# A change to a kernel

A Trainium2 kernel in raw Bass. Each change is traced through the code before it is run; then its result is given, and at the end why.

## The inputs

From the reference program:

~~~python
D_MODEL = 1024
BATCH = 1
SEQ = 512
DEPTH = 1
GRID_W = 64
CTX_LEN = 256
MLA_HEADS = 8
QK_NOPE = 64
QK_ROPE = 32
QK_DIM = QK_NOPE + QK_ROPE
V_DIM = 64
Q_LORA = 384
KV_LORA = 256
ROPE_THETA = 10000.0
Q_BLOCK = 128
F_GROUPS = 4
F_GROUP_DIM = 128
D_F = F_GROUPS * F_GROUP_DIM
OFF_Q = 0
OFF_KV = OFF_Q + Q_LORA
OFF_KPE = OFF_KV + KV_LORA
OFF_F = OFF_KPE + QK_ROPE
OFF_GA = OFF_F + D_F
OFF_GB = OFF_GA + D_MODEL
N_IN = OFF_GB + D_MODEL
N_EXPERTS = 16
D_EXPERT = 512
CAPACITY_FACTOR = 2
EPS = 1e-6
LRU_HEADS = 16
LRU_HEAD_DIM = 64
D_LRU = LRU_HEADS * LRU_HEAD_DIM
SC_GROUPS = 8
SC_GROUP_DIM = 64
D_SC = SC_GROUPS * SC_GROUP_DIM
D_MIX = D_LRU + D_SC
D_IN = 2 * D_LRU + 3 * D_SC
LRU_CONV_WIDTH = 4
SC_CONV_WIDTH = 3
RG_C = 8.0
D_FF = 3 * D_MODEL
FFN_CONV_WIDTH = 3
_drawn_inputs = setup_inputs
def setup_inputs(seed=0):
    out = dict(first_inputs(seed))
    for name, value in second_inputs(seed + 1).items():
        if name != "x":
            out[name + "_2"] = value
    return out
def setup_inputs(seed=0):
    import zlib
    import numpy as np
    out = dict(_drawn_inputs(seed))
    spreads = {}
    factors = {'ctx': 5.746,
     'c_ctx': 4.001,
     'b_mod': 3.425,
     'norm1_g': 8.0,
     'q_a_norm_g': 8.0,
     'kv_a_norm_g': 8.0,
     'w_q_up': 3.367,
     'q_norm_g': 8.0,
     'k_norm_g': 8.0,
     'norm2_g': 7.982,
     'norm1_g_2': 3.651,
     'lru_ba_2': 64.0,
     'lru_bx_2': 64.0,
     'norm2_g_2': 22.408,
     'final_g_2': 7.484,
     'lru_conv_b_2': 8.0}
    for name, (base, spread) in spreads.items():
        noise = np.random.default_rng([zlib.crc32(name.encode()), seed]).standard_normal(out[name].shape)
        drawn = base * np.exp(spread * noise) if base else spread * noise
        out[name] = __import__('jax').numpy.asarray(drawn.astype(out[name].dtype))
    for name, factor in factors.items():
        out[name] = (out[name] * factor).astype(out[name].dtype)
    return out
~~~

## The kernel

This version passes the check below. Parts that the changes do not touch are left out, as marked.

~~~python
import concourse.bass as bass
from concourse import mybir
from contextlib import ExitStack
F32 = mybir.dt.float32
F32R = mybir.dt.float32r
I32 = mybir.dt.int32
U32 = mybir.dt.uint32
ALU = mybir.AluOpType
ACT = mybir.ActivationFunctionType
AX = mybir.AxisListType
P = 128
T = 512
TC = 256
TK = T + TC
D = 1024
KD = D // P
EPS = 1e-6
H = 8
QK = 96
# ... lines 20 to 22 left out
QL = 384 // P
KL = 256 // P
NF = 512 // P
TT = T // P
# ... lines 27 to 37 left out
CH = 2048
NRAW = 4
NHL = 3
NEX = 17
EX_CHUNKS = 12
SECTIONS = [("s1", 19, True), ("mod_b", 16, False), ("wo", 2, True), ("w_out", 4, True),
# ... lines 44 to 51 stand in the diff
def cq_block(j, k):
    return S1_QKV + k // 4 * 32 * B + (j * 4 + k % 4) * B
# ... lines 54 to 71 left out
        self.at = {}
    def add(self, *name):
        assert name not in self.at, name
        self.at[name] = len(self.at)
# ... lines 76 to 79 left out
class Plan:
    def __init__(self):
        self.tiles = Order()
        self.bank, self.freed, self.prev = [], [], []
# ... lines 84 to 92 left out
    def add(self, *name, by="dve", raw=(), split=(), bank=None):
        t = len(self.tiles)
        self.tiles.add(*name)
        b = self.banks[(t - self.start) % self.nb] if bank is None else bank
        self.bank.append(b)
        if isinstance(by, str):
            self.counts[by] += 1
            by = (by, self.counts[by])
        self.freed.append(by)
        self.prev.append(self.owner.get(b))
        self.owner[b] = t
        for c in raw:
            self.last_user["raw", c] = t
        for c in split:
            self.last_user["split", c] = t
    def freed_count(self, t):
        return self.freed[t][1]
def section_start(name, split_only):
    n = 0
    for s, k, split in SECTIONS:
        if s == name:
# ... lines 114 to 120 stand in the diff
        nonlocal ns, nr
        out.append((split, ns if split else nr))
        ns, nr = ns + split, nr + (not split)
    for name, k, split in SECTIONS:
# ... lines 125 to 132 left out
CHUNKS = raw_chunks()
RAW_OF_RAW = [n for n, (s, _) in enumerate(CHUNKS) if not s]
RAW_OF_SPLIT = [n for n, (s, _) in enumerate(CHUNKS) if s]
# ... lines 136 to 141 stand in the diff
EX_SLOT = EX_W[2:] + [10, 11, 12, 13, 15, 16, 14] + EX_RAW + EX_W[:2]
EX_FIRST = [11, 12, 13, 14, 15, 16, 0, 1, 2, 3, 4, 5, 6, 7]
# ... lines 144 to 147 left out
def blocks(base, first, count, width=B):
    return range(base + first // CH, base + (first + count * width - 1) // CH + 1)
def split_steps():
# ... lines 151 to 159 left out
    for j in range(KL):
# ... lines 161 to 172 stand in the diff
        o.add("q", h)
# ... lines 174 to 192 left out
SPLITS = split_steps()
# ... lines 194 to 212 left out
def make_plan():
    p = Plan()
    s1 = SPLIT0["s1"]
# ... lines 216 to 233 left out
    for g in range(NF):
        p.add("f", g, by=("lo_done", SPLITS["f", g] + 1), split=blocks(s1, S1_F + g * 8 * B, 8 if g < NF - 1 else 12))
# ... lines 236 to 248 stand in the diff
                  split=[c for k in range(QL) for c in blocks(s1, q_block(half, k), 1, QW)])
    p.phase(6)
    for j in range(KD):
# ... lines 252 to 261 stand in the diff
        p.add("v", t, by="act", split=blocks(s1, S1_V, 8), bank=6 + t % 2)
# ... lines 263 to 265 left out
        p.add("qT", h, by=("lo_done", SPLITS["q", h] + 1), bank=5)
# ... lines 267 to 281 stand in the diff
            if k == SUMS_AFTER and h >= 2 and h % 2 == 0:
# ... lines 283 to 298 left out
    for t, half in X_TOK[:2]:
        p.add("x_tok", t, half, by="act")
    p.add("aff_t", bank=7)
    for t, half in X_TOK[2:]:
# ... lines 303 to 336 left out
        for half in range(2):
# ... lines 338 to 374 left out
PLAN = make_plan()
TILE = PLAN.tiles
LAST = PLAN.last_user
NSPLIT = len(RAW_OF_SPLIT)
def split_due(c):
# ... lines 380 to 385 stand in the diff
        due.append(TILE["combine", PAIRS - 1, KD - 1] + 1)
    if SPLIT0["wo"] <= c < SPLIT0["w_in_2"]:
        due.append(TILE["sT", min(1 + 2 * (c - SPLIT0["wo"]), H - 1), 5])
# ... lines 389 to 393 left out
def build(nc, stream, cols_d, x_d, ctx_d, router_d, wab_d, rope_t_d, dftc_d, ident_d, iota_d, c_rows_d, xt_d, out):
    with ExitStack() as ctx:
        base = 16512
        def at(name, kb, shape, dt=F32):
            return nc.alloc_sbuf_tensor_at(name, shape, dt, offset=base + int(kb * 1024))
        def sem(name):
            return ctx.enter_context(nc.semaphore(name))
        raw = at("raw", 0, [P, NRAW, CH])
# ... lines 402 to 404 left out
        R = 80
# ... lines 406 to 414 left out
        def part(off, n):
# ... lines 416 to 442 left out
        ckv_hi = at("ckv_hi", R + 92, [P, KL, TK], F32R)
# ... lines 444 to 451 stand in the diff
        w_kpe = at("w_kpe", R + 107, [P, KD, 2, ROPE], F32R)
        rope_t = at("rope_t", R + 111.75, [P, 2 * TT + 4, ROPE])
        rope_k = at("rope_k", R + 115, [P, 2 * TT, ROPE])
        k_raw = at("k_raw", R + 116, [P, KT, ROPE])
# ... lines 456 to 467 stand in the diff
        sqs_k = at("sqs_k", R + 108, [P, 2, T])
# ... lines 469 to 476 left out
        q_lo = [at("q_lo0", R + 20, [QK + 1, T], F32R), at("q_lo1", R + 102, [QK + 1, T], F32R)]
        k_hi = [at("k_hi0", R + 22, [QK + 1, TK], F32R), at("k_hi1", R + 86, [QK + 1, TK], F32R)]
        k_lo = [at("k_lo0", R + 25, [QK + 1, TK], F32R), at("k_lo1", R + 89, [QK + 1, TK], F32R)]
# ... lines 480 to 557 left out
        raw_full = [sem(f"raw_full{i}") for i in range(NRAW)]
# ... lines 559 to 564 left out
        w_lo_done = sem("w_lo_done")
# ... lines 566 to 568 left out
        tile_full = sem("tile_full")
        freed_act = sem("freed_act")
        freed_dve = sem("freed_dve")
        hi_done = sem("hi_done")
        lo_done = sem("lo_done")
# ... lines 574 to 591 left out
        rows_copied = sem("rows_copied")
        cols_done = sem("cols_done")
        pre_done = sem("pre_done")
        act_seq = sem("act_seq")
# ... lines 596 to 602 stand in the diff
        ksq_done = sem("ksq_done")
        ksum_done = sem("ksum_done")
        ktok_done = sem("ktok_done")
        mx_done = sem("mx_done")
        o_full = sem("o_full")
        v_done = sem("v_done")
        resid_done = sem("resid_done")
# ... lines 610 to 613 left out
        ids_done = sem("ids_done")
# ... lines 615 to 620 left out
        logit_max = sem("logit_max")
# ... lines 622 to 628 left out
        act_done = sem("act_done")
        act_t_done = sem("act_t_done")
        conv_done = sem("conv_done")
# ... lines 632 to 650 left out
        lru_i_done = sem("lru_i_done")
# ... lines 652 to 658 stand in the diff
        block = ctx.enter_context(nc.Block())
        def col(name, j=0, n=1):
            return cols[:, COLS[name] + j:COLS[name] + j + n]
        def bank(*name):
            return psum[:, PLAN.bank[TILE[name]], :]
        s1_kpe = SPLIT0["s1"] + S1_KPE // CH, S1_KPE % CH
        def full(eng, *name):
            eng.wait_ge(tile_full, TILE[name] + 1)
        @block.sync
        def _(sp):
            sp.dma_start(cols[:], cols_d).then_inc(cols_in, 16)
            def load(n, slot):
                sp.dma_start(raw[:, slot, :], stream[n, :, :]).then_inc(raw_full[slot], 16)
# ... lines 672 to 693 left out
            def refill(n):
                split, k = CHUNKS[n - NRAW]
# ... lines 696 to 708 left out
                    sp.wait_ge(tile_full, LAST["split", LAST_SPLIT - NHL + (i - NRAW) // 2] + 1)
# ... lines 710 to 739 left out
        def _(pool):
# ... lines 741 to 750 left out
            def lo(c, slot, raw_slot):
                pool.wait_ge(w_hi_done, c + 1)
                if LAST_SPLIT <= c < LAST_SPLIT + NHL:
                    pool.wait_ge(ex_used, last_in(4 + NHL + slot) + 1)
                if c == LAST_SPLIT + 1:
                    pool.wait_ge(lo_done, SPLITS["g", KD - 1] + 1)
                    w = slice(0, CH // 2)
                    nc.gpsimd.tensor_tensor(w_lo[:, slot, w], raw[:, raw_slot, w], w_hi[:, slot, w].bitcast(F32),
                                            ALU.subtract).then_inc(w_lo_half, 1)
                    w = slice(CH // 2, CH)
                    nc.gpsimd.tensor_tensor(w_lo[:, slot, w], raw[:, raw_slot, w], w_hi[:, slot, w].bitcast(F32),
                                            ALU.subtract).then_inc(w_lo_done, 1)
                    return
                w = slice(0, CH // 2)
                nc.gpsimd.tensor_tensor(w_lo[:, slot, w], raw[:, raw_slot, w], w_hi[:, slot, w].bitcast(F32), ALU.subtract)
                w = slice(CH // 2, CH)
                nc.gpsimd.tensor_tensor(w_lo[:, slot, w], raw[:, raw_slot, w], w_hi[:, slot, w].bitcast(F32),
                                        ALU.subtract).then_inc(w_lo_done, 1)
            def gather_tokens():
                pool.wait_ge(xt_in, 16 * len(X_TOK))
                for i in range(PAIRS):
# ... lines 772 to 774 left out
                    nc.gpsimd.indirect_dma_start(
                        out=xg[:, i % 2, :], out_offset=None, in_=xt_d,
                        in_offset=bass.IndirectOffsetOnAxis(ap=ids[:, i:i + 1], axis=0)).then_inc(gathered[i % 2], 16)
            def add_probs(h):
                if h >= 2:
                    pool.wait_ge(tile_full, TILE["sums", h // 2 - 1] + 1)
                acc = psums[h % 2]
                for k in range(1, KT if h < H - 1 else KT - 1):
                    pool.wait_ge(freed_act, PLAN.freed_count(TILE["sT", h, k]))
# ... lines 784 to 787 left out
            for c in range(1, NSPLIT):
                if SPLIT0["wo"] <= c <= SPLIT0["wo"] + NHL:
                    add_probs(2 * (c - SPLIT0["wo"]))
                    add_probs(2 * (c - SPLIT0["wo"]) + 1)
                    if c > SPLIT0["wo"]:
                        pool.wait_ge(att_done, c - SPLIT0["wo"])
# ... lines 794 to 799 stand in the diff
            seen = [0]
            def open_tile(*name):
                t = TILE[name]
                prev = PLAN.prev[t]
                if prev is not None:
                    pe.wait_ge(freeing[PLAN.freed[prev][0]], PLAN.freed_count(prev))
                return psum[:, PLAN.bank[t], :]
            def weights(base, off, width):
                c, o = base + off // CH, off % CH
                assert o + width <= CH
                if c == 0 and seen[0] == 0 and o + width <= CH // 2:
                    if o == 0:
                        pe.wait_ge(w_lo_first, 1)
                    return w_hi[:, 0, o:o + width], w_lo[:, 0, o:o + width]
                if c == LAST_SPLIT + 1 and o + width <= CH // 2:
                    if o == 0:
                        pe.wait_ge(w_lo_half, 1)
                elif c + 1 > seen[0]:
                    pe.wait_ge(w_lo_done, c + 1)
                    seen[0] = c + 1
                return w_hi[:, c % NHL, o:o + width], w_lo[:, c % NHL, o:o + width]
            def mm3(o, w, x, start, stop):
                mm(o, w[0], x[0], start=start, stop=False)
                mm(o, w[0], x[1], start=False, stop=False)
                return mm(o, w[1], x[0], start=False, stop=stop)
            def done(ins):
                ins.then_inc(tile_full, 1)
# ... lines 827 to 831 left out
                o = open_tile("rows", g)
# ... lines 833 to 955 left out
            def latent_columns(k):
# ... lines 957 to 959 left out
                for t in range(2 * k, min(2 * k + 2, TT + KT)):
                    src, at_ = (sq_q, t) if t < TT else (sq_kv, t - TT)
# ... lines 962 to 968 left out
            pe.wait_ge(freed_act, PLAN.freed_count(TILE["kpe", 1]))
# ... lines 970 to 973 left out
            open_tile("ssq_c")
# ... lines 975 to 1000 stand in the diff
                    tok = slice(t * P, t * P + P)
                    for k in range(QL):
                        last = mm3(o[:, 0:QW], (cq_hi[:, k, tok], cq_lo[:, k, tok]), weights(s1, q_block(half, k), QW),
                                   k == 0, k == QL - 1)
                    done(last)
            for j in range(KD):
# ... lines 1007 to 1023 stand in the diff
                    last = mm3(o, (ckv_hi[:, k, tok], ckv_lo[:, k, tok]), weights(s1, off + k * T, T),
# ... lines 1025 to 1027 left out
                token_rows(open_tile("uk", t), t, S1_K)
            for t in range(KT):
                token_rows(open_tile("v", t), t, S1_V)
            def head_t(h):
                for s in range(2):
                    o = open_tile("kT", h, s)
                    for i, t in enumerate(range(0, TT) if s == 0 else range(TT, KT)):
                        pe.wait_ge(ktok_done, t + 1)
# ... lines 1036 to 1038 left out
                pe.wait_ge(qtok_done, (h // HH + 1) * TT)
# ... lines 1040 to 1043 left out
            def max_tile(h, q, s):
                b = h % 2
                o = open_tile("mx", h, q, s)
                pe.wait_ge(hi_done, SPLITS["q", h] + 1)
                done(mm(o[:, 0:KH], q_hi[b][0:QK, q * P:(q + 1) * P], k_hi[b][0:QK, s * KH:(s + 1) * KH],
                        start=True, stop=True))
            def max_pair(h, q):
                for s in range(2):
                    max_tile(h, q, s)
            def max_row(h):
                o = open_tile("mx_row", h)
                pe.wait_ge(mx_done, h + 1)
# ... lines 1056 to 1069 stand in the diff
                for s in range(2):
                    last = mm(psum[s * VD:s * VD + VD, 6 + h % 2, :], v[:, k + s, h * VD:h * VD + VD], probs[k + s][:],
# ... lines 1072 to 1074 left out
            def prob_sums(j):
# ... lines 1076 to 1078 left out
                if tail:
# ... lines 1080 to 1082 left out
                    done(mm(o[VD:P, :], ones[:, 0:VD], psums[1][:], start=False, stop=True))
                    return
# ... lines 1085 to 1091 stand in the diff
                    o = open_tile("sT", h, k)
                    if k == 0:
                        pe.wait_ge(lo_done, SPLITS["q", h] + 1)
                        pe.wait_ge(freed_act, PLAN.freed_count(TILE["mx_row", h]))
                    tok = slice(k * P, k * P + P)
# ... lines 1097 to 1451 left out
            def token_tile(n):
# ... lines 1453 to 1463 left out
                for k in range(4):
                    w, tok, j = slice(k * P, (k + 1) * P), slice(t * P, (t + 1) * P), half * 4 + k
# ... lines 1466 to 1470 left out
            def half_columns(s):
                tok = slice(s * FH, s * FH + FH)
# ... lines 1473 to 1492 left out
        def _(act):
            A = nc.scalar.activation
            nsplit = [0]
            def split_weights(t):
                while 0 < nsplit[0] < NSPLIT and SPLIT_DUE[nsplit[0]] <= t:
                    c = nsplit[0]
                    n = RAW_OF_SPLIT[c]
# ... lines 1500 to 1505 stand in the diff
                    nsplit[0] += 1
            def take(*name):
                split_weights(TILE[name])
                full(act, *name)
                return bank(*name)
            def hi(dst, src, **kw):
                A(dst, src, ACT.Identity if "bias" in kw else ACT.Copy, **kw).then_inc(hi_done, 1)
# ... lines 1513 to 1557 left out
            def square(dst, src):
                A(dst, src, ACT.Square).then_inc(sq_done, 1)
# ... lines 1560 to 1569 left out
            A(k_rows[:, 0:T], take("kpe", 0)[0:2 * ROPE, :], ACT.Copy).then_inc(freed_act, 1)
# ... lines 1571 to 1574 left out
            A(k_rows[:, T:TK], take("kpe", 1)[0:2 * ROPE, 0:TC], ACT.Copy).then_inc(freed_act, 1)
            for g in range(NF):
                hi(f_hi[:, g, :], take("f", g))
# ... lines 1578 to 1598 stand in the diff
                for t in range(TT):
# ... lines 1600 to 1604 left out
            for j in range(KD):
                A(ga[:, j, :], take("ga", j), ACT.Sigmoid).then_inc(freed_act, 1)
# ... lines 1607 to 1614 stand in the diff
                    act.wait_ge(ksum_done, t - 1)
                A(sqs_k[:, t % 2, :], o, ACT.Square).then_inc(ksq_done, 1)
            for t in range(KT):
                A(v[:, t, :], take("v", t), ACT.Copy, scale=rcol[:, TT + t:TT + t + 1]).then_inc(freed_act, 1)
# ... lines 1619 to 1627 left out
            def max_row(h):
                A(q_hi[h % 2][QK:QK + 1, :], take("mx_row", h)[0:1, :], ACT.Copy, scale=-1.0).then_inc(freed_act, 1)
            def output(h):
                act.wait_ge(o_full, h + 1)
                r0 = (h % 2) * VD
                A(att[r0:r0 + VD, h // 2, :], psum[VD - r0:2 * VD - r0, 6 + h % 2, :], ACT.Copy).then_inc(o_raw, 1)
            def output_sums(j):
# ... lines 1635 to 1637 left out
                A(rs_first[:], o[:, 0:FH], ACT.Copy)
# ... lines 1639 to 1646 stand in the diff
                if h + 1 < H:
                    for part in range(3):
                        head_hi(h + 1, part)
                for k in range(KT):
# ... lines 1651 to 1653 left out
                    A(probs[k][:], o, ACT.Exp, scale=QK ** -0.5).then_inc(freed_act, 1)
# ... lines 1655 to 1674 left out
            def residual_squares(names, buf, base, slots=2, part=None, acc=None):
                for j in range(KD):
# ... lines 1677 to 1681 left out
                    if acc is None:
                        dst = buf[:, j, :]
# ... lines 1684 to 1861 left out
        def _(dve):
            V = nc.vector
            n = [0]
            def link(ins):
                n[0] += 1
                ins.then_inc(dve_seq, 1)
                dve.wait_ge(dve_seq, n[0])
            def pre_(ins):
                ins.then_inc(pre_done, 1)
            def lo(dst, src, hi_part, *name):
                dve.wait_ge(hi_done, SPLITS[name] + 1)
                return V.tensor_tensor(dst, src, hi_part.bitcast(F32), ALU.subtract)
            def take(*name):
                full(dve, *name)
                return bank(*name)
# ... lines 1877 to 1909 left out
            def norm(count, mk_pre, mk_lo, first=0):
# ... lines 1911 to 1915 left out
            def mk0(src, a, r, w):
                def f(j):
# ... lines 1918 to 1921 left out
                    dst = first_pre if w == "h" and j == 0 else pre[:, j % 2, 0:src.shape[2]]
# ... lines 1923 to 1925 left out
            def lo0(dst, hi_t, i, w, width):
                def f(j):
                    dve.wait_ge(hi_done, SPLITS[w, j] + 1)
                    src = first_pre if w == "h" and j == 0 else pre[:, j % 2, 0:width]
# ... lines 1930 to 1942 left out
            inverse_norms(take("ssq_cc"), 2, [(0, 2, 1.0 / D)])
# ... lines 1944 to 1949 stand in the diff
                                       op1=ALU.subtract).then_inc(lo_done, 1)
            sums = [0]
            def latent_sum(dst, src, squares):
                dve.wait_ge(sq_done, 5 + squares)
                V.tensor_tensor(dst, dst, src, ALU.add).then_inc(latent_sums, 1)
# ... lines 1955 to 1963 left out
            dve.wait_ge(hi_done, SPLITS["ckv_c", KL - 1] + 1)
# ... lines 1965 to 1976 left out
            def rotary_keys():
# ... lines 1978 to 1987 left out
                src, sin = view(k_raw[:, 0:TT, :]), view(rope_k[:, TT:2 * TT, :])
# ... lines 1989 to 1997 left out
            evac_lo(f_lo[:, 2, :], f_hi[:, 2, :], "f", 2)
            inverse_norms(take("ssq_c"), 10, [(0, 4, 1.0 / (QL * P)), (4, 6, 1.0 / (KL * P))])
# ... lines 2000 to 2020 stand in the diff
                for t in range(TT):
# ... lines 2022 to 2036 left out
            def q_rows(half):
                if half == 1:
                    full(dve, "uq", 1, TT - 1)
                for t in range(TT):
# ... lines 2041 to 2043 left out
                    dst = q_tok[half][:, t, :, :]
                    sin = rope_t[:, TT + t, :].rearrange("p (a f c) -> p a f c", a=2, f=2)
# ... lines 2046 to 2054 left out
                    V.tensor_tensor(dst[:, :, NOPE:QK], dst[:, :, NOPE:QK], r.to_broadcast([P, HH, ROPE]), ALU.mult)\
                        .then_inc(qtok_done, 1)
            for half in range(2):
# ... lines 2058 to 2080 stand in the diff
            link(V.tensor_scalar(ks_v[:], ks_v[:], 1.0 / QK, EPS, ALU.mult, ALU.add))
# ... lines 2082 to 2085 left out
            for t in range(KT):
                r = r_k[:, t, :].unsqueeze(2)
                V.tensor_tensor(k_tok[t][:, :, 0:NOPE], bank("uk", t).rearrange("p (h d) -> p h d", h=H),
                                r_nope[:, t, :].unsqueeze(2).to_broadcast([P, H, NOPE]), ALU.mult)
                V.tensor_tensor(k_tok[t][:, :, NOPE:QK], kr_tok[:, t, :].unsqueeze(1).to_broadcast([P, H, ROPE]),
                                r.to_broadcast([P, H, ROPE]), ALU.mult).then_inc(ktok_done, 1)
            full(dve, "v", KT - 1)
            V.memset(q_lo[1][QK:QK + 1, :].bitcast(F32), 0.0).then_inc(v_done, 1)
            def head_part(name, dst, hi_, tile, w, g):
                dve.wait_ge(hi_done, SPLITS[name] + 1)
                V.scalar_tensor_tensor(out=dst[0:QK, w], in0=bank(*tile)[0:QK, 0:w.stop - w.start],
                                       scalar=cols[0:QK, COLS[g]:COLS[g] + 1], in1=hi_[0:QK, w].bitcast(F32),
                                       op0=ALU.mult, op1=ALU.subtract).then_inc(lo_done, 1)
# ... lines 2099 to 2221 left out
            V.tensor_copy(tok_affs[:, :, :, 0:2], col("tok", 0, 2 * TT).rearrange("p (t c) -> p t c", c=2).unsqueeze(2)
                          .to_broadcast([P, TT, PAIRS, 2]))
# ... lines 2224 to 2486 left out
def kernel(**inputs):
# ... lines 2488 to 2492 left out
    def tiles(w, m=B):
        k, n = w.shape
        return w.reshape(k // P, P, n // m, m).transpose(1, 2, 0, 3).reshape(P, -1)
    def rows(w):
# ... lines 2497 to 2503 left out
    ang = 2 * np.pi * ((tt[:, None] * tt[None, :]) % T) / T
    norm = 1.0 / np.sqrt(T * P)
# ... lines 2506 to 2512 stand in the diff
    for axis, pos in enumerate((tt // 64, tt % 64)):
        an = (pos.astype(f)[:, None] * inv[None, :]).astype(f)
# ... lines 2515 to 2529 left out
    mod = w_mod[:, 2 * D:].T.reshape(-1, P, D).transpose(1, 0, 2).reshape(P, -1)
    w_in = a["w_in"][0]
# ... lines 2532 to 2543 stand in the diff
        parts += [(ckv_first_block(j, k), wkv[k * P:(k + 1) * P, j * P:(j + 1) * P]) for j in range(KL) if k < 2]
    for half in range(2):
        for k in range(QL):
            parts.append((q_block(half, k), wqu[k * P:(k + 1) * P, half * QW:(half + 1) * QW]))
    s1 = pad(parts, 19 * CH)
# ... lines 2549 to 2613 left out
~~~

## The check

Each version is built for the chip and then run in the instruction-level simulator with its race detector on. The run must end, and the outputs must be finite and agree with the reference within bounds. A version can fail by a data race, a semaphore race, a deadlock, NaN or inf, wrong values, a read of memory that it has not written, or a refusal by the build. The simulator fills memory that was never written with NaN and refuses most reads of bytes that still belong to an earlier tile. The race detector takes semaphore waits and drains, with what follows from them, as order. Queue order serves between TensorE's matmuls and transposes, except in the row-tile case below; on another engine it does not order a compute instruction's write after an earlier compute instruction's read, whatever the distance. It also counts as data races, when nothing orders them, two engines on one PSUM bank and 32-partition quadrant, reads included; two matmuls from different row tiles of one tiling mode into one bank and quadrant; and two Pool instructions in which different Q7 cores both read or both write the same 16 partitions, the cores being counted from each operand's start partition. A wait on an engine's compute instruction covers its earlier compute instructions. Most reads of SBUF or PSUM bytes last written under another tensor's name are refused, padding included.

## Change 1, to the kernel above

~~~diff
--- before.py
+++ after.py
@@ -44,8 +44,11 @@
             ("w_in_2", 14, True), ("w_out_2", 6, True), ("ffn", 36, True)]
 B = 128
 S1_QKV, S1_KPE, S1_F, S1_DFT = 0, 44 * B, 46 * B, 80 * B
-S1_Q, S1_GA, S1_GB, S1_K, S1_V = 96 * B, 115 * B, 179 * B, 260 * B, 268 * B
-S1_FO = [(243 + j * NF) * B if j < KD // 2 else (276 + (j - KD // 2) * NF) * B for j in range(KD)]
+S1_Q, S1_GA, S1_GB, S1_K, S1_V = 96 * B, 115 * B, 179 * B, 272 * B, 280 * B
+FO_PARTS = [(15, 243 * B, (0, 1)), (16, 256 * B, (2, 3, 7)), (18, 288 * B, (4, 5, 6))]
+S1_FO = {j: first + i * 5 * B for _, first, js in FO_PARTS for i, j in enumerate(js)}
+CF = 64
+EW = T // 2 + 2
 FH = T // 2
 HH = H // 2
 QW = HH * QK
@@ -114,7 +117,7 @@
             return n
         if split or not split_only:
             n += k
-MOD_BEHIND = {8: 1, 9: 1, 10: 2, 11: 2, 12: 2, 13: 2, 14: 2, 15: 2, 16: 2}
+MOD_BEHIND = {8: 1, 9: 1, 10: 2, 11: 2, 12: 2, 13: 2, 14: 2, 15: 2, 16: 1, 17: 1}
 def raw_chunks():
     out, ns, nr = [], 0, 0
     def add(split):
@@ -136,6 +139,7 @@
 SPLIT0 = {s: section_start(s, True) for s, _, sp in SECTIONS if sp}
 RAW_N = {s: sum(k for _, k, _ in SECTIONS[:i]) for i, (s, _, _) in enumerate(SECTIONS)}
 LAST_SPLIT = SPLIT0["w_in_2"]
+FO_CHUNKS = [SPLIT0["s1"] + c for c, _, _ in FO_PARTS]
 RING_EX = RAW_N["w_in_2"]
 EX_RAW = [(RING_EX + i) % NRAW for i in range(NRAW)]
 EX_W = [s for c in range(LAST_SPLIT, LAST_SPLIT + NHL) for s in (4 + c % NHL, 4 + NHL + c % NHL)]
@@ -161,12 +165,12 @@
         o.add("ckv_c", j)
     for g in range(NF):
         o.add("f", g)
-    for g in range(NF + 1):
-        if g < NF:
-            o.add("f_ch", g, 0)
-            o.add("f_ch", g, 1)
-        if g >= 1:
-            o.add("four", g - 1)
+    for g in range(NF):
+        o.add("f_ch", g)
+    for gp in range(2):
+        o.add("four_e", gp)
+        o.add("four_s", gp)
+    o.add("four_x")
     for h in range(H):
         o.add("k", h, 0)
         o.add("k", h, 1)
@@ -236,13 +240,12 @@
         if g == 1:
             p.add("kr", by=("kr_done", 1), bank=6)
             p.add("ssq_c", by=("rcol_done", 3), bank=7)
-    for g in range(NF + 1):
-        if g < NF:
-            p.add("f_ch", g, 0, by=("lo_done", SPLITS["f_ch", g, 0] + 1))
-            p.add("f_ch", g, 1, by=("lo_done", SPLITS["f_ch", g, 1] + 1))
-        if g >= 1:
-            p.add("four_s", g - 1, by="act", split=blocks(s1, S1_DFT, 16))
-            p.add("four", g - 1, by=("four_done", g), split=blocks(s1, S1_DFT, 16))
+    for g in range(NF):
+        p.add("f_ch", g, by=("lo_done", SPLITS["f_ch", g] + 1))
+    for gp in range(2):
+        p.add("four_e", gp, by=("lo_done", SPLITS["four_e", gp] + 1), split=blocks(s1, S1_DFT, 16))
+        p.add("four_s", gp, by=("lo_done", SPLITS["four_s", gp] + 1), split=blocks(s1, S1_DFT, 16))
+    p.add("four_x", by=("lo_done", SPLITS["four_x"] + 1), split=blocks(s1, S1_DFT, 16))
     for half in range(2):
         for t in range(TT):
             p.add("uq", half, t, by=("qtok_done", half * TT + t + 1), bank=half * TT + t,
@@ -252,10 +255,11 @@
         p.add("ga", j, by="act", split=blocks(s1, S1_GA + j * 8 * B, 8))
     for j in range(KD):
         p.add("gb", j, by="act", split=blocks(s1, S1_GB + j * 8 * B, 8))
-    def four_o(j, bank=None):
-        p.add("four_o", j, by=("resid_done", j + 1), split=blocks(s1, S1_FO[j], NF), bank=bank)
+    def four_o(j, name, bank=None):
+        p.add(name, j, by=("resid_done", j + 1) if name == "four_o" else "act", split=blocks(s1, S1_FO[j], 5), bank=bank)
     for j in range(KD // 2):
-        four_o(j)
+        four_o(j, "four_o")
+        four_o(j, "four_d")
     for t in range(KT):
         p.add("uk", t, by=("ktok_done", t + 1), split=blocks(s1, S1_K, 8), bank=t)
     for t in range(KT):
@@ -267,15 +271,17 @@
     def max_pair(h, q):
         for s in range(2):
             p.add("mx", h, q, s, bank=3 + s)
-    four_o(4, 0)
+    for j, b in ((4, (6, 7)), (5, (0, 1))):
+        four_o(j, "four_o", b[0])
+        four_o(j, "four_d", b[1])
     head_t(0)
-    four_o(5, 1)
-    for j in (6, 7):
-        four_o(j, (2, 0)[j - 6])
-        for i in range(4 * (j - 6), 4 * (j - 5)):
-            p.add("mx", 0, i // 2, i % 2, bank=6 + i % 2)
+    for j, b in ((6, (2, 1)), (7, (7, 6))):
+        four_o(j, "four_o", b[0])
+        max_pair(0, 2 * (j - 6))
+        four_o(j, "four_d", b[1])
+        max_pair(0, 2 * (j - 6) + 1)
     head_t(1)
-    p.add("mx_row", 0, by="act", bank=2)
+    p.add("mx_row", 0, by="act", bank=0)
     for h in range(H):
         for k in range(KT):
             p.add("sT", h, k, by="act", bank=k % 3)
@@ -380,6 +386,8 @@
     due = [LAST["split", c - NHL] + 1] if c >= NHL else [(TILE["rows", 0], TILE["rows", 1], TILE["rows", 1] + 1)[c]]
     if c >= SPLIT0["w_in_2"]:
         due.append(TILE["gate_e", PAIRS - 1] + 1)
+    if c == FO_CHUNKS[2]:
+        due.append(TILE["uk", 3])
     if c == LAST_SPLIT + 1:
         due.append(TILE["combine", PAIRS - 1, 0] + 1)
     if c == LAST_SPLIT + 2:
@@ -444,8 +452,14 @@
         ckv_lo = at("ckv_lo", R + 98, [P, KL, TK], F32R)
         f_hi = at("f_hi", R + 32, [P, NF, T], F32R)
         f_lo = at("f_lo", R + 40, [P, NF, T], F32R)
-        fc_hi = at("fc_hi", R + 48, [P, 2, 2, 2, 256], F32R)
-        fc_lo = at("fc_lo", R + 56, [P, 2, 2, 2, 256], F32R)
+        fc_hi = at("fc_hi", R + 48, [P, TT, 2, NF, CF], F32R)
+        fc_lo = at("fc_lo", R + 56, [P, TT, 2, NF, CF], F32R)
+        e_hi = at("e_hi", R + 32, [P, 2, EW], F32R)
+        e_lo = at("e_lo", R + 34.03125, [P, 2, EW], F32R)
+        o_hi = at("o_hi", R + 36.0625, [P, 2, FH], F32R)
+        o_lo = at("o_lo", R + 38.0625, [P, 2, FH], F32R)
+        four_d = [at("four_d0", R + 31, [P, FH]), at("four_d1", R + 40.0625, [P, FH])]
+        xs = at("xs", R + 120.75, [32 + NF, EW], F32R)
         ga = at("ga", R + 48, [P, KD, T])
         gbf = at("gbf", R + 64, [P, KD, T])
         k_rows = at("k_rows", R + 104, [2 * ROPE, TK])
@@ -456,12 +470,10 @@
         k_sq = at("k_sq", R + 116.75, [P, KT, ROPE])
         k_sw = at("k_sw", R + 117.5, [P, TT, 2, 2, 8])
         kr_tok = at("kr_tok", R + 113.25, [P, KT, ROPE])
-        dftc = at("dftc", R + 119, [P, 256])
-        dftc_hi = at("dftc_hi", R + 120, [P, 256], F32R)
-        dftc_lo = at("dftc_lo", R + 121, [P, 256], F32R)
+        dftc = at("dftc", R + 119, [P, 2 * CF])
+        dftc_hi = at("dftc_hi", R + 119.5, [P, 2 * CF], F32R)
+        dftc_lo = at("dftc_lo", R + 120, [P, 2 * CF], F32R)
         c_rows = at("c_rows", R + 104, [P, D])
-        four_f = at("four_f", R + 72, [P, 2, T])
-        four_sin = at("four_sin", R + 76, [P, 2, FH])
         sqs_q = at("sqs_q", R + 64, [P, 2, QW])
         q_sw = at("q_sw", R + 67, [P, HH, 2, 2, 8])
         q_tok = [at("q_tok0", R + 114, [P, TT, HH, QK]), at("q_tok1", R + 80, [P, TT, HH, QK])]
@@ -596,7 +608,8 @@
         dve_seq = sem("dve_seq")
         ones_done = sem("ones_done")
         kr_done = sem("kr_done")
-        four_done = sem("four_done")
+        fo_folded = sem("fo_folded")
+        rows_set = sem("rows_set")
         qsq_done = sem("qsq_done")
         qsum_done = sem("qsum_done")
         qtok_done = sem("qtok_done")
@@ -652,7 +665,7 @@
         gl_done = sem("gl_done")
         ffz_done = sem("ffz_done")
         freeing = {"act": freed_act, "dve": freed_dve, "lo_done": lo_done, "resid_done": resid_done,
-                   "four_done": four_done, "ids_done": ids_done, "kr_done": kr_done, "qtok_done": qtok_done, "ktok_done": ktok_done, "logit_max": logit_max, "rows_copied": rows_copied, "act_done": act_done, "conv_done": conv_done,
+                   "ids_done": ids_done, "kr_done": kr_done, "qtok_done": qtok_done, "ktok_done": ktok_done, "logit_max": logit_max, "rows_copied": rows_copied, "act_done": act_done, "conv_done": conv_done,
                    "pre_done": pre_done, "accg_done": accg_done, "accu_done": accu_done,
                    "silu_e": silu_e, "act_t_done": act_t_done,
                    "rcol_done": rcol_done, "lru_b_done": lru_b_done, "gcol_done": gcol_done}
@@ -794,6 +807,15 @@
                 if c == LAST_SPLIT:
                     gather_tokens()
                 lo(c, c % NHL, RAW_OF_SPLIT[c] % NRAW)
+                if c == FO_CHUNKS[2] - 1:
+                    pool.wait_ge(tile_full, TILE["gb", KD - 1] + 1)
+                    pool.wait_ge(w_lo_done, c + 1)
+                    nc.gpsimd.memset(k_hi[0][QK:QK + 1, :].bitcast(F32), 1.0).then_inc(rows_set, 1)
+                    pool.wait_ge(rows_set, 1)
+                    nc.gpsimd.memset(k_lo[0][QK:QK + 1, :].bitcast(F32), 0.0).then_inc(rows_set, 1)
+                    pool.wait_ge(rows_set, 2)
+                    nc.gpsimd.memset(q_lo[0][QK:QK + 1, :].bitcast(F32), 0.0).then_inc(rows_set, 1)
+                    pool.wait_ge(rows_set, 3)
         @block.tensor
         def _(pe):
             mm = nc.tensor.matmul
@@ -975,26 +997,27 @@
             fourier_in(2, latent_columns)
             rcols[0] += 1
             fourier_in(3)
-            for g in range(NF + 1):
-                if g < NF:
-                    pe.wait_ge(lo_done, SPLITS["f", g] + 1)
-                    for half in range(2):
-                        o = open_tile("f_ch", g, half)
-                        for t in range(2):
-                            tok = slice((2 * half + t) * P, (2 * half + t + 1) * P)
-                            last = mm3(o[:, t * 256:(t + 1) * 256], (f_hi[:, g, tok], f_lo[:, g, tok]),
-                                       (dftc_hi[:], dftc_lo[:]), True, True)
-                        done(last)
-                if g >= 1:
-                    pe.wait_ge(lo_done, SPLITS["f_ch", g - 1, 1] + 1)
-                    for name, part, first, n in (("four_s", 1, FH, FH), ("four", 0, 0, FH + 2)):
-                        o = open_tile(name, g - 1)
-                        a = slice(part * P, part * P + P)
-                        for t in range(TT):
-                            x_hi, x_lo = weights(s1, S1_DFT + t * T, T)
-                            last = mm3(o[:, 0:n], (fc_hi[:, (g - 1) % 2, t // 2, t % 2, a], fc_lo[:, (g - 1) % 2, t // 2, t % 2, a]),
-                                       (x_hi[:, first:first + n], x_lo[:, first:first + n]), t == 0, t == TT - 1)
-                        done(last)
+            for g in range(NF):
+                pe.wait_ge(lo_done, SPLITS["f", g] + 1)
+                o = open_tile("f_ch", g)
+                for t in range(TT):
+                    tok = slice(t * P, (t + 1) * P)
+                    last = mm3(o[:, t * 2 * CF:(t + 1) * 2 * CF], (f_hi[:, g, tok], f_lo[:, g, tok]),
+                               (dftc_hi[:], dftc_lo[:]), True, True)
+                done(last)
+            def positions(name, part, first, n, channels, rows=P):
+                o = open_tile(*name)[0:rows, 0:n]
+                for t in range(TT):
+                    x_hi, x_lo = weights(s1, S1_DFT + t * T, T)
+                    last = mm3(o, (channels(fc_hi[:, t, part, :, :]), channels(fc_lo[:, t, part, :, :])),
+                               (x_hi[:, first:first + n], x_lo[:, first:first + n]), t == 0, t == TT - 1)
+                done(last)
+            for gp in range(2):
+                pe.wait_ge(lo_done, SPLITS["f_ch", 2 * gp + 1] + 1)
+                pair = lambda x: x[:, 2 * gp:2 * gp + 2, :].rearrange("p g c -> p (g c)")
+                positions(("four_e", gp), 0, 0, EW, pair)
+                positions(("four_s", gp), 1, FH, FH, pair)
+            positions(("four_x",), 1, 0, EW, lambda x: x[:, :, 0], NF)
             for half in range(2):
                 for t in range(TT):
                     o = open_tile("uq", half, t)
@@ -1007,17 +1030,22 @@
                 done(project(open_tile("ga", j), s1, S1_GA + j * 8 * B, B, ks, hx))
             for j in range(KD):
                 done(project(open_tile("gb", j), s1, S1_GB + j * 8 * B, B, ks, hx))
-            pe.wait_ge(lo_done, SPLITS["four", NF - 1] + 1)
-            def four_out(j, behind=None):
-                o = open_tile("four_o", j)
-                for k in range(NF):
-                    last = mm3(o, weights(s1, S1_FO[j] + k * B, B), (f_hi[:, k, :], f_lo[:, k, :]), k == 0, k == NF - 1)
-                    if k == NF - 1:
-                        done(last)
-                    if behind is not None:
-                        behind(k)
+            pe.wait_ge(lo_done, SPLITS["four_x"] + 1)
+            def four_even(j):
+                o = open_tile("four_o", j)[:, 0:EW]
+                for gp in range(2):
+                    mm3(o, weights(s1, S1_FO[j] + gp * B, B), (e_hi[:, gp, :], e_lo[:, gp, :]), gp == 0, False)
+                x_hi, x_lo = weights(s1, S1_FO[j] + 4 * B, B)
+                mm(o, x_hi[0:32 + NF, :], xs[:], start=False, stop=False)
+                done(mm(o, x_lo[0:NF, :], xs[0:NF, :], start=False, stop=True))
+            def four_odd(j):
+                o = open_tile("four_d", j)[:, 0:FH]
+                for gp in range(2):
+                    last = mm3(o, weights(s1, S1_FO[j] + (2 + gp) * B, B), (o_hi[:, gp, :], o_lo[:, gp, :]), gp == 0, gp == 1)
+                done(last)
             for j in range(KD // 2):
-                four_out(j)
+                four_even(j)
+                four_odd(j)
             def token_rows(o, t, off):
                 tok = slice(t * P, t * P + P)
                 for k in range(KL):
@@ -1056,14 +1084,20 @@
                 for q in range(TT):
                     last = nc.tensor.transpose(o[0:1, q * P:(q + 1) * P], mxq[:, q:q + 1], ident[:])
                 done(last)
-            four_out(4)
+            for j in (4, 5):
+                four_even(j)
+                four_odd(j)
             head_t(0)
-            four_out(5)
-            four_out(6, lambda k: max_tile(0, k // 2, k % 2))
-            four_out(7, lambda k: max_tile(0, 2 + k // 2, k % 2))
+            for j in (6, 7):
+                four_even(j)
+                max_pair(0, 2 * (j - 6))
+                four_odd(j)
+                max_pair(0, 2 * (j - 6) + 1)
             head_t(1)
             max_row(0)
             def pv_pair(h, k):
+                if k == 0 and h == 0:
+                    pe.wait_ge(resid_done, KD)
                 if k == 0 and h >= 2:
                     pe.wait_ge(o_sum, h - 1)
                 pe.wait_ge(freed_act, PLAN.freed_count(TILE["sT", h, k + 1]))
@@ -1085,7 +1119,8 @@
                 for s in range(2):
                     last = mm(o[s * VD:s * VD + VD, :], ones[:, 0:VD], psums[s][:], start=True, stop=True)
                 done(last)
-            pe.wait_ge(v_done, 2)
+            pe.wait_ge(v_done, 1)
+            pe.wait_ge(rows_set, 3)
             for h in range(H):
                 b = h % 2
                 for k in range(KT):
@@ -1500,6 +1535,8 @@
                     if SPLIT_DUE[c]:
                         act.wait_ge(tile_full, SPLIT_DUE[c])
                     act.wait_ge(raw_full[n % NRAW], 16 * (n // NRAW + 1))
+                    if c in FO_CHUNKS:
+                        act.wait_ge(fo_folded, FO_CHUNKS.index(c) + 1)
                     if LAST_SPLIT <= c < LAST_SPLIT + NHL:
                         act.wait_ge(ex_used, last_in(4 + c % NHL) + 1)
                     A(w_hi[:, c % NHL, :], raw[:, n % NRAW, :], ACT.Copy).then_inc(w_hi_done, 1)
@@ -1578,21 +1615,12 @@
                 if g == 2:
                     full(act, "kr")
                     act.dma_start(c_rows[:], c_rows_d).then_inc(c_rows_in, 16)
-            for g in range(NF + 1):
-                if g < NF:
-                    for half in range(2):
-                        full(act, "f_ch", g, half)
-                        o = bank("f_ch", g, half)
-                        if g >= 2:
-                            full(act, "four", g - 2)
-                        hi(fc_hi[:, g % 2, half, :, :], o.rearrange("p (t c) -> p t c", t=2))
-                if g >= 1:
-                    full(act, "four_s", g - 1)
-                    A(four_sin[:, g % 2, :], bank("four_s", g - 1)[:, 0:FH], ACT.Copy).then_inc(freed_act, 1)
-                    if g == NF - 1:
-                        split_weights(TILE["four", g - 1])
-                    act.wait_ge(four_done, g)
-                    hi(f_hi[:, g - 1, :], four_f[:, g % 2, :])
+            for g in range(NF):
+                hi(fc_hi[:, :, :, g, :], take("f_ch", g).rearrange("p (t s c) -> p t s c", t=TT, s=2))
+            for gp in range(2):
+                hi(e_hi[:, gp, :], take("four_e", gp)[:, 0:EW])
+                hi(o_hi[:, gp, :], take("four_s", gp)[:, 0:FH])
+            hi(xs[0:NF, :], take("four_x")[0:NF, 0:EW])
             act.wait_ge(c_rows_in, 16)
             A(c_rows[:], c_rows[:], ACT.Silu).then_inc(c_rows_done, 1)
             for half in range(2):
@@ -1607,8 +1635,13 @@
             act.wait_ge(qtok_done, 2 * TT)
             for j in range(KD):
                 A(gbf[:, j, :], take("gb", j), ACT.Sigmoid).then_inc(freed_act, 1)
+            def four_copy(j):
+                o = take("four_d", j)
+                if j >= 2:
+                    act.wait_ge(resid_done, j - 1)
+                A(four_d[j % 2][:], o[:, 0:FH], ACT.Copy).then_inc(freed_act, 1)
             for j in range(KD // 2):
-                split_weights(TILE["four_o", j])
+                four_copy(j)
             for t in range(KT):
                 o = take("uk", t)
                 if t >= 2:
@@ -1639,8 +1672,12 @@
                 if j >= 2:
                     act.wait_ge(att_done, j - 1)
                 A(rs_second[j % 2][:], o[:, FH:T], ACT.Copy).then_inc(freed_act, 1)
+            for j in (4, 5):
+                four_copy(j)
             for part in range(3):
                 head_hi(0, part)
+            for j in (6, 7):
+                four_copy(j)
             nc.scalar.preload_act_table(ACT.Exp)
             max_row(0)
             for h in range(H):
@@ -1944,6 +1981,7 @@
             norm(KD, mk0(c0, a1c, take("bc_c")[:, 0:TC], "hc"), lo0(hc_lo, hc_hi, 1, "hc", TC))
             dve.wait_ge(act_seq, 1)
             link(V.tensor_tensor(dftc_lo[:], dftc[:], dftc_hi[:].bitcast(F32), ALU.subtract))
+            link(V.memset(xs[:].bitcast(F32), 0.0))
             def latent_lo(dst, src, hi_part, gain, *name):
                 dve.wait_ge(hi_done, SPLITS[name] + 1)
                 V.scalar_tensor_tensor(out=dst, in0=src, scalar=gain, in1=hi_part.bitcast(F32), op0=ALU.mult,
@@ -2000,21 +2038,16 @@
             dve.wait_ge(rcol_done, 3)
             V.tensor_tensor(r2, rcol, rcol, ALU.mult)
             evac_lo(f_lo[:, 3, :], f_hi[:, 3, :], "f", 3)
-            for g in range(NF + 1):
-                if g < NF:
-                    for half in range(2):
-                        o = take("f_ch", g, half)
-                        dve.wait_ge(hi_done, SPLITS["f_ch", g, half] + 1)
-                        V.tensor_tensor(fc_lo[:, g % 2, half, :, :], o.rearrange("p (t c) -> p t c", t=2),
-                                        fc_hi[:, g % 2, half, :, :].bitcast(F32), ALU.subtract).then_inc(lo_done, 1)
-                if g >= 1:
-                    dve.wait_ge(freed_act, PLAN.freed_count(TILE["four_s", g - 1]))
-                    o, s, y = take("four", g - 1), four_sin[:, g % 2, :], four_f[:, g % 2, :]
-                    V.tensor_copy(y[:, 0:FH + 1:FH], o[:, 0:FH + 1:FH])
-                    V.tensor_tensor(y[:, 1:FH], o[:, 1:FH], s[:, 1:FH], ALU.add)
-                    V.tensor_tensor(y[:, T - 1:FH:-1], o[:, 1:FH], s[:, 1:FH], ALU.subtract).then_inc(four_done, 1)
-                    dve.wait_ge(four_done, g)
-                    lo(f_lo[:, g - 1, :], y, f_hi[:, g - 1, :], "four", g - 1).then_inc(lo_done, 1)
+            def four_lo(dst, hi_part, src, *name):
+                dve.wait_ge(hi_done, SPLITS[name] + 1)
+                V.tensor_tensor(dst, src, hi_part.bitcast(F32), ALU.subtract).then_inc(lo_done, 1)
+            for g in range(NF):
+                four_lo(fc_lo[:, :, :, g, :], fc_hi[:, :, :, g, :],
+                        take("f_ch", g).rearrange("p (t s c) -> p t s c", t=TT, s=2), "f_ch", g)
+            for gp in range(2):
+                four_lo(e_lo[:, gp, :], e_hi[:, gp, :], take("four_e", gp)[:, 0:EW], "four_e", gp)
+                four_lo(o_lo[:, gp, :], o_hi[:, gp, :], take("four_s", gp)[:, 0:FH], "four_s", gp)
+            four_lo(xs[32:32 + NF, :], xs[0:NF, :], take("four_x")[0:NF, 0:EW], "four_x")
             rope_tables(0, rope_t)
             def q_sums(half):
                 v_ = bank("uq", half, 0)[:, QW:QW + TT * HH]
@@ -2058,23 +2091,40 @@
                 q_sums(half)
                 q_rows(half)
             dve.wait_ge(c_rows_done, 1)
+            def fold_four(i):
+                c, first, js = FO_PARTS[i]
+                n = RAW_OF_SPLIT[FO_CHUNKS[i]]
+                dve.wait_ge(raw_full[n % NRAW], 16 * (n // NRAW + 1))
+                w = raw[:, n % NRAW, first - c * CH:first - c * CH + len(js) * 5 * B].rearrange("p (j b) -> p j b", b=5 * B)
+                a, b = w[:, :, 0:2 * B], w[:, :, 2 * B:4 * B]
+                link(V.tensor_tensor(a, a, b, ALU.add))
+                V.scalar_tensor_tensor(out=b, in0=b, scalar=-2.0, in1=a, op0=ALU.mult, op1=ALU.add).then_inc(fo_folded, 1)
+            def four_gate(j):
+                o, d = take("four_o", j), four_d[j % 2]
+                dve.wait_ge(freed_act, PLAN.freed_count(TILE["four_d", j]))
+                V.tensor_tensor(o[:, T - 1:FH:-1], o[:, 1:FH], d[:, 1:FH], ALU.subtract)
+                link(V.tensor_tensor(o[:, 1:FH], o[:, 1:FH], d[:, 1:FH], ALU.add))
+                V.tensor_tensor(gbf[:, j, :], o, gbf[:, j, :], ALU.mult).then_inc(resid_done, 1)
             for c in range(16):
                 modulation_b(c)
-            def four_gate(j):
-                o = take("four_o", j)
-                dve.wait_ge(freed_act, PLAN.freed_count(TILE["gb", j]))
-                V.tensor_tensor(gbf[:, j, :], o, gbf[:, j, :], ALU.mult).then_inc(resid_done, 1)
-            for j in range(KD // 2):
-                four_gate(j)
-            V.memset(k_hi[0][QK:QK + 1, :].bitcast(F32), 1.0)
-            V.memset(k_lo[0][QK:QK + 1, :].bitcast(F32), 0.0)
-            V.memset(q_lo[0][QK:QK + 1, :].bitcast(F32), 0.0)
-            V.memset(k_hi[1][QK:QK + 1, :].bitcast(F32), 1.0)
-            V.memset(k_lo[1][QK:QK + 1, :].bitcast(F32), 0.0).then_inc(v_done, 1)
+                if c == 4:
+                    V.memset(k_hi[1][QK:QK + 1, :].bitcast(F32), 1.0)
+                    V.memset(k_lo[1][QK:QK + 1, :].bitcast(F32), 0.0)
+                if c == 11:
+                    fold_four(0)
+                if c == 13:
+                    fold_four(1)
+                if c == 14:
+                    four_gate(0)
+                    four_gate(1)
+            four_gate(2)
+            four_gate(3)
             for t in range(KT):
                 dve.wait_ge(ksq_done, t + 1)
                 V.tensor_reduce(ks_v[:, t, :], sqs_k[:, t % 2, :].rearrange("p (h d) -> p h d", h=H), AX.X, ALU.add)\
                     .then_inc(ksum_done, 1)
+                if t == 2:
+                    fold_four(2)
             dve.wait_ge(ksum_done, KT)
             link(V.tensor_tensor(ks_v[:], ks_v[:], r2[:, TT:TT + KT].unsqueeze(2).to_broadcast([P, KT, H]), ALU.mult))
             link(V.tensor_tensor(ks_v[:], ks_v[:], kpe_s.unsqueeze(2).to_broadcast([P, KT, H]), ALU.add))
@@ -2506,7 +2556,8 @@
     dft = rows(np.concatenate([np.cos(ang[:, :FH + 1]), -np.sin(ang[:, 1:FH])], axis=1).astype(f))
     cc = np.arange(P)
     angc = 2 * np.pi * ((cc[:, None] * cc[None, :]) % P) / P
-    dftc = np.concatenate([np.cos(angc) * norm, np.sin(angc) * norm], axis=1).astype(f)
+    dftc = np.concatenate([np.cos(angc[:, :1]) * (norm / 2), np.cos(angc[:, 1:CF]) * norm, np.cos(angc[:, CF:CF + 1]) * norm,
+                           np.sin(angc[:, 1:CF]) * norm], axis=1).astype(f)
     nfreq = ROPE // 4
     inv = (1.0 / (f(10000.0) ** (np.arange(nfreq, dtype=f) / f(nfreq)))).astype(f)
     rope = np.zeros((ROPE, 2, T), f)
@@ -2532,12 +2583,17 @@
     offs = np.cumsum([0, 384, 256, 32, 512, 1024, 1024])
     wq, wkv, wkpe, wf, wga, wgb = (w_in[:, offs[i]:offs[i + 1]] for i in range(6))
     wqu, wkvu = a["w_q_up"][0], a["w_kv_up"][0].reshape(256, H, NOPE + VD)
-    wfo = tiles(a["w_fourier"][0])
+    wfo = a["w_fourier"][0].reshape(NF, P, KD, B)
+    mirror = (P - np.arange(CF)) % P
     parts = [(S1_KPE, rows(wkpe)), (S1_F, tiles(wf)),
              (S1_DFT, dft), (S1_GA, tiles(wga)), (S1_GB, tiles(wgb)),
              (S1_V, rows(wkvu[:, :, NOPE:].reshape(256, H * VD))), (S1_K, rows(wkvu[:, :, :NOPE].reshape(256, H * NOPE)))]
     for j in range(KD):
-        parts.append((S1_FO[j], wfo[:, j * NF * B:(j + 1) * NF * B]))
+        parts += [(S1_FO[j] + gp * B, wfo[2 * gp:2 * gp + 2, :CF, j].reshape(P, B)) for gp in range(2)]
+        parts += [(S1_FO[j] + (2 + gp) * B, wfo[2 * gp:2 * gp + 2, mirror, j].reshape(P, B)) for gp in range(2)]
+        middle = np.zeros((P, B), f)
+        middle[0:NF] = middle[32:32 + NF] = wfo[:, CF, j]
+        parts.append((S1_FO[j] + 4 * B, middle))
     for k in range(KD):
         parts += [(cq_block(j, k), wq[k * P:(k + 1) * P, j * P:(j + 1) * P]) for j in range(QL)]
         parts += [(ckv_block(j, k), wkv[k * P:(k + 1) * P, j * P:(j + 1) * P]) for j in range(KL)]
~~~

### Trace

1. Hunks in order.
 - Constants: S1_K and S1_V move to 272B and 280B. FO_PARTS, S1_FO as a dict, CF=64 and EW=258 are new.
 - MOD_BEHIND shifts one mod_b chunk from behind 16 to behind 17. FO_CHUNKS is new.
 - Split order and plan: one f_ch per group, then four_e, four_s and four_x, plus four_o/four_d tiles with new banks. mx_row 0 moves to bank 0.
 - split_due gains a term for FO_CHUNKS[2].
 - SBUF: fc reshaped; e_hi, e_lo, o_hi, o_lo, four_d and xs added; dftc shrunk; four_f and four_sin dropped.
 - Semaphores: fo_folded and rows_set in, four_done out.
 - Pool: three row memsets. PE: positions, four_even, four_odd and a resid_done wait in pv_pair.
 - ACT: fo_folded wait, new hi copies, four_copy.
 - DVE: xs memset, four_lo, fold_four, a new four_gate, moved memsets.
 - Host: halved DC channel column, mirrored and middle weight rows.

2. Chunk layout, 16 blocks of B per chunk. gb ends at 179+64=243. Part 0 is 243..253 (chunk 15), part 1 is 256..271 (16), K and V are 272..288 (17), part 2 is 288..303 (18). No overlap appears, and 19 chunks hold 304 blocks. MOD_BEHIND sums to 2+12+2=16, which agrees with the section length of mod_b.

3. SBUF in bytes from R+32 KiB. e_hi takes 2·258·4=2064 and e_lo starts at 2080. e_lo ends at 4144 and o_hi starts at 4160. o_hi ends at 6208, where o_lo starts, and o_lo ends at 8256, where four_d1 starts. dftc, dftc_hi and dftc_lo take 512 bytes each, R+119 to R+120.5. xs takes 1032 bytes from R+120.75, inside the span the old dftc tensors held to R+122. q_tok0 ends at R+120. The holder of R+31 before four_d0 is not printed, so nothing is claimed of it.

4. Is e_hi written while f_hi is still read? ACT copies after `take("four_e", gp)`. PE issues four_e after every f_ch matmul, and f_ch waited on `SPLITS["f", g]` in lo_done, so DVE's reads of f_hi precede as well. The tile_full wait carries all of that.

5. Arithmetic. Cosine column 0 is halved while the fold gives a'=2W for channel 0. b'=-2W+2W=0 there, which cancels the cos-64 column held at sine index 0. four_x carries channel 64 through weight rows 0..3 and 32..35, so `x_hi[0:32 + NF, :]` against xs forms hi·hi and hi·lo, and x_lo[0:4] adds lo·hi. Rows 4..31 of xs are zeroed by `link(V.memset(xs...))`, and ACT's later write follows through lo_done and tile_full. Values are consistent.

6. Could fold_four hang ACT? Chunk 15 is due at gb 4 (last user of chunk 12 is gb 3). ACT waits fo_folded>=1, which DVE posts after modulation_b(11). If mod chunks stand behind the named s1 chunks, the order is s14, m10, m11, s15, m12, m13, s16, m14, s17, m15, s18. m11 needs m8 consumed, and s15 needs m9, so DVE advances without ACT's conversion of s15. m14 needs s15 consumed, and DVE has already passed fold 0. Part 2: due is uk 3; DVE's fold after t==2 needs ksq_done 3, which ACT posted at uk 2. No cycle in the printed lines.

7. fold_four itself. `link(V.tensor_tensor(a, a, b, ALU.add))` completes before the second instruction overwrites b. ACT reads after fo_folded and Pool after w_hi_done, so the raw bytes are ordered.

8. Pool memsets. Each writes partition 96 alone, after `TILE["gb", KD - 1] + 1` and w_lo_done, with rows_set between them. PE waits `rows_set, 3`. gb needs chunks up to 15 and Pool has finished 17 by then, so no block arises. Fine.

9. four_gate, j=0. After the freed_act wait for four_d 0, DVE issues:
 `V.tensor_tensor(o[:, T - 1:FH:-1], o[:, 1:FH], d[:, 1:FH], ALU.subtract)`
 `link(V.tensor_tensor(o[:, 1:FH], o[:, 1:FH], d[:, 1:FH], ALU.add))`
 The first reads PSUM columns 1..255 and writes 511..257. The second writes columns 1..255. Is there a wait between them? link evaluates its argument first, so the second add is issued before link's increment and `dve.wait_ge(dve_seq, n[0])`. The first has neither link nor increment, so the wait comes only after the second. The second therefore overwrites bytes the first reads, with queue order only. The check states that on an engine other than TensorE queue order does not order a write after an earlier read. The Trainium skill's VectorE page likewise says the per-instruction DRAIN is a start-to-start gap and not a visibility fence. Nothing closes this one.

10. Does the same happen to the third instruction? It reads o after the link wait, which covers both earlier writes, and writes gbf. four_d reuse is guarded by `act.wait_ge(resid_done, j - 1)`. Only the pair in step 9 is open, and it recurs at every gate call.

11. Tail of the heads. `pe.wait_ge(resid_done, KD)` before the first pv matmul covers banks 6 and 7. mx pairs on banks 3 and 4 need DVE's reductions before PE reuses them; the DVE order of gates 4..7 against mx stands in left-out lines and is not guessed.

12. Operand rules. Each DVE instruction in four_gate has one PSUM input. xs[32:36] is written from partition 0 with one SBUF and one PSUM input. EW is even like the old FH+2. No refusal is seen.

13. Weighing. The unlinked write after read on o[:, 1:FH] is present at the first four_gate(0), on every schedule, and no left-out line stands between the two instructions. Layout, weights and the fold handshake hold where printed. The forecast is a data race on PSUM columns 1..255 of the four_o tile, both accesses by VectorE.

Verdict before the run: it fails with a data race (chance of passing: 17 in 100).

### Result

The version passed the check.

## Why change 1 passed

A near version failed with a data race:

~~~text
RaceCondition: Serialization hazard (Pool instruction with Q7 core 6 writing SBUF partitions 96-111 then Pool instruction with Q7 core 0 writing SBUF partitions 96-111): the earlier instruction is Pool instruction #43 and engine Pool is only synchronized with Pool instructions through #39 when the current instruction issues; two Q7 cores both reading, or both writing, the same 16 SBUF partitions at the same time can corrupt data and hang the Pool engine (seen on trn2 hardware). Make the Pool engine wait for the earlier instruction's completion before it issues the current one.
Earlier instruction:
[cut]
~~~

From that version to this one (the hunks that bear on the fault; 3 others are left out):

~~~diff
--- before.py
+++ after.py
@@ -608,4 +610,5 @@
         kr_done = sem("kr_done")
         fo_folded = sem("fo_folded")
+        rows_set = sem("rows_set")
         qsq_done = sem("qsq_done")
         qsum_done = sem("qsum_done")
@@ -807,7 +810,11 @@
                 if c == FO_CHUNKS[2] - 1:
                     pool.wait_ge(tile_full, TILE["gb", KD - 1] + 1)
-                    nc.gpsimd.memset(k_hi[0][QK:QK + 1, :].bitcast(F32), 1.0)
-                    nc.gpsimd.memset(k_lo[0][QK:QK + 1, :].bitcast(F32), 0.0)
-                    nc.gpsimd.memset(q_lo[0][QK:QK + 1, :].bitcast(F32), 0.0).then_inc(v_done, 1)
+                    pool.wait_ge(w_lo_done, c + 1)
+                    nc.gpsimd.memset(k_hi[0][QK:QK + 1, :].bitcast(F32), 1.0).then_inc(rows_set, 1)
+                    pool.wait_ge(rows_set, 1)
+                    nc.gpsimd.memset(k_lo[0][QK:QK + 1, :].bitcast(F32), 0.0).then_inc(rows_set, 1)
+                    pool.wait_ge(rows_set, 2)
+                    nc.gpsimd.memset(q_lo[0][QK:QK + 1, :].bitcast(F32), 0.0).then_inc(rows_set, 1)
+                    pool.wait_ge(rows_set, 3)
         @block.tensor
         def _(pe):
~~~

The tightest place is Pool's three row memsets. `lo` ends with a 128-partition `tensor_tensor`, in which Q7 core 6 writes partitions 96-111. The memsets address `[QK:QK + 1, :]`; their operand starts at partition 96, so core 0 does the writing there. Two cores writing the same 16 partitions without a wait is the hazard the message names, and both the message and the stated check count cores from the operand's start.

The near version had only `pool.wait_ge(tile_full, TILE["gb", KD - 1] + 1)`. `gb` 7 covers blocks 235 to 242, so it needs s1 chunk 15 at most, while Pool had already issued `lo` for 16 and 17. At two instructions a chunk that is four behind, which fits "through #39" against #43; #43 is likely chunk 17's second half.

`pool.wait_ge(w_lo_done, c + 1)` closes that gap. The closing `pool.wait_ge(rows_set, 3)` guards the reverse order, core 0 and then core 6 in the next `lo`; its absence alone was not run. The three memsets share core 0, so the waits between them do not serve this hazard.

The fold handshake also holds: chunk 18's conversion is due at `TILE["uk", 3]`, and of ACT's `uk` squares DVE's `fold_four(2)` needs only `ksq_done` 3, which ACT posts at `uk` 2.

The trace in hindsight. Step 9 went wrong. It took `link(V.tensor_tensor(o[:, 1:FH], o[:, 1:FH], d[:, 1:FH], ALU.add))`, placed after the mirrored subtract, for a race on every schedule, and steps 10 and 13 repeat it. Its reading of the code is right: no wait separates the two, and by the stated rule the pair looks open. The run reported nothing, and no printed line says why. What was assumed without checking is that the detector flags this pair. The Trainium skill's DRAIN warning, cited there, was measured for reads after writes; the step stretched it to a write after a read, for which that page gives no measurement. The simulator's pass does not settle the chip.

Step 8 reached the right lines but gave no Q7 reason. Its "Pool has finished 17 by then" holds only through the `w_lo_done` wait; at the `gb` wait chunk 17 has been issued but is not known to be finished. It should have set core 6 of `lo` against core 0 of `k_hi[0][QK:QK + 1, :]`, and noted that the `gb` wait reaches only chunk 15, so `w_lo_done` carries the order.

Step 6 counted the fold order correctly, and its due point at `uk` 3 stands.

To carry over. When a Pool instruction starting at a partition other than 0 is put beside full-partition Pool work, count the Q7 cores from each operand's start and look for a wait on the neighbour's completion on both sides. A warning measured for a read after a write does not by itself prove a fault in a write after a read.
